# A change to a kernel

A Trainium2 kernel in raw Bass. Each change is traced through the code before it is run; then its result is given, and at the end why.

## The inputs

From the reference program:

~~~python
D_MODEL = 1024
BATCH = 1
SEQ = 1024
DEPTH = 2
DEC_BATCH = 8
DEC_SEQ = 4
PAST_LEN = 8192
PAGE_SIZE = 128
MIX_WIDTH = D_MODEL
MLA_DIM = MIX_WIDTH // 2
RWKV_DIM = MIX_WIDTH // 4
CONV_DIM = MIX_WIDTH - MLA_DIM - RWKV_DIM
MLA_HEADS = 8
MLA_V_DIM = MLA_DIM // MLA_HEADS
MLA_NOPE_DIM = 64
MLA_ROPE_DIM = 32
MLA_Q_RANK = 192
MLA_KV_RANK = 128
ROPE_THETA = 10000.0
ATTN_SCALE = (MLA_NOPE_DIM + MLA_ROPE_DIM) ** -0.5
Q_BLOCK = 128
RWKV_HEAD_DIM = 64
RWKV_HEADS = RWKV_DIM // RWKV_HEAD_DIM
DECAY_LORA = 64
ICLR_LORA = 64
GATE_LORA = 128
GN_EPS = 64e-5
CONV_WIDTH = 3
MLA_PROJ = MLA_Q_RANK + MLA_KV_RANK + MLA_ROPE_DIM
RWKV_PROJ = 3 * RWKV_DIM + DECAY_LORA + ICLR_LORA + GATE_LORA
CONV_PROJ = 3 * CONV_DIM
IN_COLS = MLA_PROJ + RWKV_PROJ + CONV_PROJ
N_GROUPS = 4
EXPERTS_PER_GROUP = 8
N_EXPERTS = N_GROUPS * EXPERTS_PER_GROUP
TOP_K = 2
EXPERT_FF = 256
MOE_BLOCK = 128
ALPHA = (2 * DEPTH) ** 0.25
BETA = (8 * DEPTH) ** -0.25
LN_EPS = 1e-5
RMS_EPS = 1e-6
~~~

The reference program's inputs, by name, type and shape:

~~~text
x_prompt: float32 [1, 1024, 1024]
x_sample: float32 [8, 4, 1024]
cache_ckv: float32 [2, 640, 128, 128]
cache_krope: float32 [2, 640, 128, 32]
state_wkv: float32 [2, 8, 4, 64, 64]
state_shift: float32 [2, 8, 1024]
state_conv: float32 [2, 8, 2, 256]
page_table: int32 [8, 64]
ln_in_g: float32 [1024]
ln_in_b: float32 [1024]
w_in: float32 [2, 1024, 2144]
g_qn: float32 [2, 192]
w_uq: float32 [2, 192, 8, 96]
g_kvn: float32 [2, 128]
w_uk: float32 [2, 128, 8, 64]
w_uv: float32 [2, 128, 8, 64]
mu_shift: float32 [2, 1024]
w0: float32 [2, 256]
w_decay: float32 [2, 64, 256]
a0: float32 [2, 256]
w_iclr: float32 [2, 64, 256]
w_gate_out: float32 [2, 128, 256]
k_k: float32 [2, 256]
k_a: float32 [2, 256]
r_k: float32 [2, 4, 64]
lnx_g: float32 [2, 256]
lnx_b: float32 [2, 256]
conv_w: float32 [2, 3, 256]
w_out: float32 [2, 1024, 1024]
ln1_g: float32 [2, 1024]
ln1_b: float32 [2, 1024]
w_group_router: float32 [2, 1024, 4]
b_group_router: float32 [2, 4]
w_expert_router: float32 [2, 1024, 32]
b_expert_router: float32 [2, 32]
w_exp_gate: float32 [2, 32, 1024, 256]
w_exp_up: float32 [2, 32, 1024, 256]
w_exp_down: float32 [2, 32, 256, 1024]
ln2_g: float32 [2, 1024]
ln2_b: float32 [2, 1024]
~~~

## The kernel

This version passes the check below. Parts that the changes do not touch are left out, as marked.

~~~python
from contextlib import ExitStack
import math
import numpy as np
import concourse.bass as bass
from concourse import mybir
F32 = mybir.dt.float32
I32 = mybir.dt.int32
ACT = mybir.ActivationFunctionType
ALU = mybir.AluOpType
AX = mybir.AxisListType
ds = bass.ds
L, D, P = 2, 1024, 128
SEQ, NB, NT = 1024, 8, 4
NPT = SEQ // P
TILES = NPT + 1
WS = NB * NT
TOK = SEQ + WS
# ... lines 18 to 24 left out
RH = 4
# ... lines 26 to 37 stand in the diff
DECAY = -0.5 * float(np.exp(-0.5))
# ... lines 39 to 43 left out
C_ID, C_ONES, C_LT = 0, 128, 256
C_MP, C_MS = 384, 384 + 5 * 64
C_EYE = C_MS + 5 * 32
C_HSEL = C_EYE + 64
C_SEL4 = C_HSEL + 2
C_NEWM = C_SEL4 + 32
C_ROWM = C_NEWM + NB * WS
C_REV = C_ROWM + NB
# ... lines 52 to 73 stand in the diff
R_GQ, R_GKV, R_LXG, R_LXB, R_BR = 0, 192, 320, 576, 832
R_END = 868
def constants():
# ... lines 77 to 82 left out
    for base, chunk in ((C_MP, 64), (C_MS, NT)):
# ... lines 84 to 101 left out
    c[:, C_REV:C_REV + NE] = NE - np.arange(NE)
    tok = i[:, None] + P * np.arange(TILES)[None, :]
# ... lines 104 to 113 stand in the diff
    return c
def rope_tables():
    pos = np.concatenate([np.arange(SEQ), 8192 + np.arange(WS) % NT]).astype(np.float32)
# ... lines 117 to 128 left out
        self.sem, self.count, self.made = sem, {}, 0
    def plan(self, stage, steps):
        for s in steps:
            assert (stage, s) not in self.count, (stage, s)
            self.count[stage, s] = len(self.count) + 1
    def at(self, stage, step):
        return self.count[stage, step]
    def mark(self, stage, step):
        self.made += 1
        assert self.count[stage, step] == self.made, (stage, step, self.count[stage, step], self.made)
        return 1
# ... lines 140 to 168 left out
def plan(T):
    heads = range(NH)
    T["dve"].plan("init", ["zero", "idx"])
    for l in range(L + 1):
# ... lines 173 to 220 left out
        for i in range(NPT + 1):
            if i:
                two = i > 4
# ... lines 224 to 232 left out
        for n in range(TILES):
# ... lines 234 to 241 left out
            if n == TILES - 1:
                T["dve"].plan(("route", l), ["E6"])
# ... lines 244 to 264 stand in the diff
            return ctx.enter_context(nc.semaphore(name))
        T = {n: Track(sem(n + "_done")) for n in "pe act dve pool pe_a act_a dve_a pool_a pe_b act_b dve_b pe_s act_s dve_s".split()}
        plan(T)
        pe_m, act_m, dve_m, pool_m, pe_a, act_a, dve_a, pool_a, pe_b, act_b, dve_b, pe_s, act_s, dve_s = T.values()
        three, four = range(3), range(4)
        consts_in, zero_out = sem("consts_in"), sem("zero_out")
        x_in, y_out, ya_in = ([sem(f"{n}{u}") for u in three] for n in ("x_in", "y_out", "ya_in"))
# ... lines 272 to 275 left out
        mixA_out, mixS_out, mixC_out = sem("mixA_out"), sem("mixS_out"), sem("mixC_out")
        ckv_in, kr_in = [sem(f"ckv_in{u}") for u in four], [sem(f"kr_in{u}") for u in range(2)]
        rcst_in, w_out_s, ln1_in, mixT_in, hx_in, x_out = sem("rcst_in"), sem("w_out_s"), sem("ln1_in"), [sem(f"mixT_in{u}") for u in three], [sem(f"hx_in{u}") for u in three], sem("x_out")
        xb_in, yb_out = [sem("xb_in0"), sem("xb_in1")], sem("yb_out")
        guA_in, dnA_in = ([sem(f"{n}A_in{u}") for u in range(A_SLOTS)] for n in ("gu", "dn"))
        guB_in, dnB_in = ([sem(f"{n}B_in{u}") for u in range(B_SLOTS)] for n in ("gu", "dn"))
        def sb(name, shape, dt=F32, scope=ctx):
            return scope.enter_context(nc.sbuf_tensor(name, shape, dt))
        cst = sb("cst", [P, C_END])
        ident, ones = cst[:, C_ID:C_ID + P], cst[:, C_ONES:C_ONES + P]
        vec, vech, omu = sb("vec", [P, V_END]), sb("vech", [P, 6]), sb("omu", [P, 8])
        rows = sb("rows", [P, R_END])
# ... lines 288 to 290 left out
        snmx, sneg, sden, sdn = sb("snmx", [32, 8]), sb("sneg", [P, 4]), sb("sden", [P, 8]), sb("sdn", [32, 8])
# ... lines 292 to 299 stand in the diff
            c_a, c_b, c_x, c_h = ([sb(f"c_{n}{u}", [P, D], scope=s) for u in three] for n in "abxh")
            lnr = sb("lnr", [P, 2 * D], scope=s)
# ... lines 302 to 327 left out
        with ExitStack() as s:
            w_out = sb("w_out", [P, 8, D], scope=s)
            o_mixT, o_h = ([sb(f"o_{n}{u}", [P, D], scope=s) for u in three] for n in ("mixT", "h"))
# ... lines 331 to 347 stand in the diff
        yt, yt2 = grams[:, 0:256], grams[:, 256:512]
# ... lines 349 to 367 left out
        ps = ctx.enter_context(nc.psum_tensor("ps", [P, 4096], F32))
        pA, pB, pC, pD = (ps[:, 1024 * k:1024 * k + 1024] for k in range(4))
        bank = [ps[:, 512 * k:512 * k + 512] for k in range(8)]
        K, Q = bank[:4], bank[4:]
# ... lines 372 to 374 left out
        def bc(t, shape):
            return t.unsqueeze(len(shape) - 1).to_broadcast(shape)
# ... lines 377 to 386 left out
        xd, mixd, ybd, pd, pm = (scratch[n] for n in ("xd", "mixd", "ybd", "pd", "pm"))
        block = ctx.enter_context(nc.Block())
        @block.sync
        def _(sp):
            def load_layer(l):
                if l:
                    sp.wait_ge(pe_a.sem, pe_a.at(("a", l - 1, NPT - 1), "mixT"))
                    sp.wait_ge(dve_a.sem, dve_a.at(("a", l - 1, NPT - 1), "yn"))
# ... lines 395 to 402 stand in the diff
            def load_state(l):
                for dst, src in ((vec[:], "vec"), (shp[:].rearrange("p f t -> p (f t)"), "shp"), (cvs[:], "cvs")):
                    sp.dma_start(dst, a[src][l]).then_inc(state_in, 16)
# ... lines 406 to 414 stand in the diff
                if l:
# ... lines 416 to 430 left out
            def load_tile(l, i):
                n = l * TILES + (0 if i == NPT else i + 1)
                W = WS if i == NPT else P
                before = None if n == 0 else ("a", l, i - 1) if 0 < i < NPT else ("a", l, NPT) if i == 0 else ("a", l - 1, NPT - 1)
# ... lines 435 to 466 left out
            def begin_output(l):
# ... lines 468 to 476 left out
                for k in range(1, 7):
                    sp.dma_start(w_out[:, k, :], a["w_out"][l][:, D * k:D * k + D]).then_inc(w_out_s, 16)
# ... lines 479 to 482 left out
                sp.dma_start(mixed(i)[:, 4:8, :W], mixC[:, :, :W]).then_inc(mixC_out, 16)
# ... lines 484 to 489 stand in the diff
                if l == 0:
                    load_norm(0)
                    load_state(0)
# ... lines 493 to 539 left out
                for n, i in enumerate(OUT_ORDER):
# ... lines 541 to 546 left out
                    if i == NPT - 1:
                        store_mixA(l, NPT - 1)
                        sp.wait_ge(mixA_out, 16 * NPT * (l + 1))
# ... lines 550 to 553 left out
                    if n >= 3:
# ... lines 555 to 567 stand in the diff
            sp.wait_ge(st_out, 96 * L)
        @block.gpsimd
        def _(pool):
# ... lines 571 to 607 left out
            def later_pages(l, b):
                k = ("satt", l, b)
                if b:
                    pool.wait_ge(pe_b.sem, pe_b.at(("att", l, b - 1), f"pt7.{int(b > 4)}"))
                pages(l, b, 3)
                pool.wait_ge(dve_b.sem, dve_b.at(k, "r0"))
# ... lines 614 to 650 stand in the diff
            def gather(l, t):
                if t >= 3:
                    pool.wait_ge(dve_m.sem, dve_m.at(("norm", l, t - 3), "v"))
                for k, c in enumerate((c_a, c_b)):
                    pool.indirect_dma_start(c[t % 3][:], None, ybd[:], bass.IndirectOffsetOnAxis(ap=dga[:, TILES * k + t:TILES * k + t + 1], axis=0)).then_inc(ya_in[t % 3], 16)
            for t in range(TILES):
                ln_root(("norm", 0, t))
            for l in range(L):
# ... lines 659 to 664 left out
                for i in range(NPT):
# ... lines 666 to 669 left out
                        key_root(l, i + 1)
# ... lines 671 to 702 stand in the diff
                    ln_root(("norm", l + 1, t))
# ... lines 704 to 706 left out
        def _(pe):
            def tr(out, in_, w=P):
                s = w if isinstance(w, slice) else slice(0, w)
                return pe.transpose(out, in_, ident[s, s])
            def mm(out, lhsT, rhs, start, stop):
                return pe.matmul(out, lhsT, rhs, start=start, stop=stop, skip_group_check=True)
            def transposed_rows(l, t):
                W = P if t < NPT else WS
                pe.wait_ge(dve_m.sem, dve_m.at(("norm", l, t), "x"))
# ... lines 716 to 722 stand in the diff
                m.then_inc(pe_m.sem, pe_m.mark(("proj", l), f"h{t}"))
            def feature(l, g, f):
# ... lines 725 to 729 left out
                if f == 0:
                    pe.wait_ge(act_m.sem, act_m.at(("proj", l), f"h{4 * g + 3}"))
# ... lines 732 to 736 left out
            def latent_rows(l, t):
# ... lines 738 to 744 stand in the diff
# ... lines 745 to 748 left out
            def sample_features(l):
                pe.wait_ge(act_m.sem, act_m.at(("proj", l), "h8"))
                pe.wait_ge(act_m.sem, act_m.at(("proj", l), f"F1.{NF - 2}"))
# ... lines 752 to 816 left out
                    pe.wait_ge(dve_a.sem, dve_a.at(self.k, "rows"))
# ... lines 818 to 1099 left out
                        pe.wait_ge(dve_b.sem, dve_b.at(("att", self.l, self.b - 1), "a"))
# ... lines 1101 to 1300 left out
                    m.then_inc(pe_m.sem, pe_m.mark(("lg", l, n), "xT"))
# ... lines 1302 to 1308 left out
                    m.then_inc(pe_m.sem, pe_m.mark(("lg", l, n), "lg"))
            def last_slot(l, w, t):
# ... lines 1311 to 1347 left out
                rank, chosen, before = Q[0], r_t[4], flat(r_sum)
                pe.wait_ge(dve_m.sem, dve_m.at(("route", l), "E6"))
# ... lines 1350 to 1353 left out
                pe.wait_ge(dve_m.sem, dve_m.at(("route", l), "E7"))
                mm(rank[:, 8 * NE:9 * NE], cst[:, C_LT:C_LT + P], chosen[:, 8 * NE:9 * NE], True, False)
                mm(rank[:, 8 * NE:9 * NE], ones, before[:, 8 * NE:9 * NE], False, True)
                mm(rank[:, 7 * NE:8 * NE], ones, before[:, 7 * NE:8 * NE], True, False)
                mm(Q[1][:, 64:64 + NE], ones, before[:, 7 * NE:8 * NE], True, False)
# ... lines 1359 to 1366 stand in the diff
                        pe.wait_ge(dve_m.sem, dve_m.at(("route", l), f"oh{c // 8}"))
# ... lines 1368 to 1394 stand in the diff
                    for c in range(2):
                        m = tr(pC[:, c * P:c * P + P], hid[:, c * P:c * P + P])
                    m.then_inc(pe_m.sem, pe_m.mark(k, f"hT{p}"))
                def dn(p, at):
                    pe.wait_ge(act_m.sem, act_m.at(k, f"hT{p}"))
# ... lines 1400 to 1428 stand in the diff
                sample_tile(l)
# ... lines 1430 to 1435 left out
        def _(act):
            def cp(out, in_):
                return act.activation(out, in_, ACT.Copy)
# ... lines 1439 to 1658 left out
                    act.wait_ge(pe_b.sem, pe_b.at(self.k, "R"))
# ... lines 1660 to 1799 left out
                    act.wait_ge(pe_m.sem, pe_m.at(("lg", l, n), "xT"))
# ... lines 1801 to 1803 left out
                    act.wait_ge(pe_m.sem, pe_m.at(("lg", l, n), "lg"))
# ... lines 1805 to 1834 left out
            def output(l):
                k = ("route", l)
                act.wait_ge(dve_m.sem, dve_m.at(k, "E8"))
                act.activation(r_g[:, 0:36], r_g[:, 0:36], ACT.Exp).then_inc(act_m.sem, act_m.mark(k, "e1"))
# ... lines 1839 to 1847 stand in the diff
                def hT(p):
                    act.wait_ge(pe_m.sem, pe_m.at(k, f"hT{p}"))
# ... lines 1850 to 1876 stand in the diff
# ... lines 1877 to 1893 left out
        def _(dve):
            def tt(out, x, y, op):
                return dve.tensor_tensor(out, x, y, op)
# ... lines 1897 to 1936 left out
            def shift_feature(l, g, f):
                n = g * NF + f
                src, dst = bank[4 + n % 2], stage[n % 4]
# ... lines 1940 to 2286 left out
                    dve.wait_ge(act_b.sem, act_b.at(self.k, "R"))
# ... lines 2288 to 2480 left out
            def choose(l, m, n, step=None):
# ... lines 2482 to 2485 left out
                best, one, two, last = (s[:, TILES * k + i:TILES * k + i + w] for k in range(4))
# ... lines 2487 to 2533 left out
                    done.then_inc(dve_m.sem, dve_m.mark(("route", l), step))
# ... lines 2535 to 2553 left out
                        dve.wait_ge(pe_m.sem, pe_m.at(("lg", l, n - 1), "xT"))
# ... lines 2555 to 2566 left out
            def last_slot(l, w, t):
# ... lines 2568 to 2577 left out
                total = K[3][0:8, P:2 * P]
# ... lines 2579 to 2605 left out
# ... lines 2606 to 2667 stand in the diff
                dve.tensor_reduce(s0, g4, AX.X, ALU.add)
# ... lines 2669 to 2674 left out
                tt(gates[:, 0, :], s2, cst[:, C_VALID:C_VALID + TILES], ALU.mult)
# ... lines 2676 to 2693 stand in the diff
                    dve.wait_ge(act_m.sem, act_m.at(k, f"gu{p}"))
                    dve.scalar_tensor_tensor(gt[:], gt[:], 1.0, pB[:, 0:256], ALU.add, ALU.mult)
                    dve.drain()
# ... lines 2697 to 2711 stand in the diff
            dve.tensor_scalar(flat_idx, flat_idx, 8.0, None, ALU.mult)
            dve.tensor_copy(erow[:], cst[:, C_ROW:C_ROW + 1])
            dve.drain()
            dve.tensor_scalar(flat_idx, flat_idx, cst[:, C_PMOD:C_PMOD + 1], None, ALU.add).then_inc(dve_m.sem, dve_m.mark("init", "idx"))
# ... lines 2716 to 2728 left out
def layout(I):
    g = {k: np.asarray(v) for k, v in I.items()}
    A = {}
# ... lines 2732 to 2762 left out
    A["shp"] = sh.reshape(L, P, -1)
    cv = np.zeros((L, P, 2, NB, 6), np.float32)
# ... lines 2765 to 2771 stand in the diff
    A["cache_kr"] = g["cache_krope"].reshape(L * POOL * 8, KP * RR)
    pages = np.repeat(g["page_table"].reshape(NB * 4, 16), 8, axis=1).T
# ... lines 2774 to 2777 left out
OUTS = {"y": (TILES * P, D), "ckv": (L * TOK, KR), "kr": (L * TOK, RR), "wkv_p": (L, P, 128), "sh_p": (L, P, 8), "cv_p": (L, P, 2, 2),
        "sh_s": (L, P, 256), "wkv_s": (L, P, 1024), "cv_s": (L, P, 96)}
def kernel(**inputs):
# ... lines 2781 to 2786 left out
    scratch = {n: nc.dram_tensor(n, s, t).ap() for n, s, t in
# ... lines 2788 to 2791 left out
    R = {n: np.asarray(r["out_" + n]) for n in OUTS}
# ... lines 2793 to 2807 left out
    return tuple(np.ascontiguousarray(v) for v in out)
~~~

## The check

Each version is built for the chip and then run in the instruction-level simulator with its race detector on. The run must end, and the outputs must be finite and agree with the reference within bounds. A version can fail by a data race, a semaphore race, a deadlock, NaN or inf, wrong values, a read of memory that it has not written, or a refusal by the build. The simulator fills memory that was never written with NaN and refuses most reads of bytes that still belong to an earlier tile.

## Change 1, to the kernel above

~~~diff
--- before.py
+++ after.py
@@ -26,12 +26,12 @@
 SCALE = (64 + 32) ** -0.5
 ALPHA = (2 * L) ** 0.25
 NE, FF, BLK = 32, 256, 64
-NBLK = -(-TOK * 2 // BLK) - 1 + NE
-NPAIR = NBLK // 2
-CAP = NBLK * BLK
-A_SLOTS, B_SLOTS = 2, 4
-SLOT, SLOT0 = 6144, 0
+assert (2 * TOK - 2) // BLK <= NE
+CAP = NE * P
+SLOT, A_PLACES, B_PLACES = 6144, (2, 3), (4, 5, 6, 0, 1)
+A_SLOTS, B_SLOTS = len(A_PLACES), len(B_PLACES)
 SKIP = L * NE * P
+NOROW = 2048
 BIG = 1e30
 LOW = -3e38
 KP = 16
@@ -52,22 +52,23 @@
 C_VALID = C_REV + NE
 C_PMOD = C_VALID + TILES
 C_MH = C_PMOD + 1
-C_OWNA, C_OWNB, C_PREVB = (C_MH + 1 + NPAIR * k for k in range(3))
-C_ROW = C_PREVB + NPAIR
+C_OWN, C_TO_A = C_MH + 1, C_MH + 1 + NE
+C_ROW = C_TO_A + NE
 C_SEG = C_ROW + 1
 C_SEG4 = C_SEG + 2 * P
-C_END = C_SEG4 + WS
-Q_COL, Q_PAIR, Q_BLK = 0, P, P + NPAIR + 1
+C_QUAD = C_SEG4 + WS
+C_END = C_QUAD + 1
 NCB = -(-TOK // BLK)
-Q_TOK = Q_BLK + NCB
+Q_COL, Q_BLK, Q_FIRST = 0, P, P + NCB - 1
+Q_TOK = Q_FIRST + NE
 Q_END = Q_TOK + 2 * TILES
 def routing_constants():
     c = np.zeros((P, Q_END), np.float32)
-    c[:, Q_COL:Q_COL + P] = np.arange(P) - P
-    c[:, Q_PAIR:Q_PAIR + NPAIR + 1] = P * np.arange(NPAIR + 1)
-    c[:, Q_BLK:Q_BLK + NCB] = BLK * np.arange(NCB)
+    c[:, Q_COL:Q_COL + P] = np.arange(P)
+    c[:, Q_BLK:Q_BLK + NCB - 1] = BLK * np.arange(1, NCB)
+    c[:, Q_FIRST:Q_FIRST + NE] = P * np.arange(NE)
     tok = np.arange(P)[:, None] + P * np.arange(TILES)[None]
-    c[:, Q_TOK:Q_END] = np.tile(np.where(tok < TOK, tok, 0), (1, 2))
+    c[:, Q_TOK:Q_END] = np.tile(tok - NOROW, (1, 2))
     return c
 V_MU, V_W0, V_A0, V_KK, V_KA, V_RK, V_CW = 0, 8, 10, 12, 14, 16, 18
 V_END = 24
@@ -104,10 +105,9 @@
     c[:, C_VALID:C_VALID + TILES] = tok < TOK
     c[:, C_PMOD] = i % 8
     c[:, C_MH] = -0.5
-    pair = np.arange(NPAIR)
-    c[:, C_OWNA:C_OWNA + NPAIR] = SLOT0 + SLOT * (pair % A_SLOTS)
-    c[:, C_OWNB:C_OWNB + NPAIR] = SLOT0 + SLOT * (A_SLOTS + pair % B_SLOTS)
-    c[:, C_PREVB:C_PREVB + NPAIR] = SLOT0 + SLOT * (A_SLOTS + (pair - 1) % B_SLOTS)
+    in_b, in_a = (SLOT * np.array([places[e % len(places)] for e in range(NE)]) for places in (B_PLACES, A_PLACES))
+    c[:, C_OWN:C_OWN + NE], c[:, C_TO_A:C_TO_A + NE] = in_b, in_a - in_b
+    c[:, C_QUAD] = 4 * NOROW + i // 32
     c[:, C_ROW] = i
     c[:, C_SEG:C_SEG + 2 * P] = np.arange(2 * P) % CH != 0
     c[:, C_SEG4:C_SEG4 + WS] = np.arange(WS) % NT != 0
@@ -244,21 +244,19 @@
             T["dve"].plan(("out", l, n), ["h1", "v", "x"])
             T["pool"].plan(("out", l, n), ["rstd"])
         T["pe"].plan(("lg", l, NPT), ["xT", "lg"])
-        T["pe"].plan(("route", l), ["rank", "be", "part", "ids"])
+        T["pe"].plan(("route", l), ["rank", "part", "ids"])
         T["act"].plan(("route", l), ["e1", "e2"])
-        T["dve"].plan(("route", l), ["E7", "E8", "diag", "rows", "oh0", "oh1", "part", "ids"])
-        T["pe"].plan(("moe", l), ["xT0", "gu0", "xT1"])
-        T["act"].plan(("moe", l), ["xT0", "gu0", "xT1"])
-        T["dve"].plan(("moe", l), ["hid0"])
-        for p in range(NPAIR):
-            T["pe"].plan(("moe", l), ([f"dn{p - 1}"] if p else []) + [f"hT{p}"] + ([f"gu{p + 1}"] if p + 1 < NPAIR else []) +
-                         ([f"xT{p + 2}"] if p + 2 < NPAIR else []))
-            T["act"].plan(("moe", l), ([f"dn{p - 1}"] if p else []) + [f"hT{p}"] + ([f"gu{p + 1}"] if p + 1 < NPAIR else []) +
-                          ([f"xT{p + 2}"] if p + 2 < NPAIR else []))
-            T["dve"].plan(("moe", l), ([f"yb{p - 1}"] if p else []) + ([f"hid{p + 1}"] if p + 1 < NPAIR else []))
-        T["pe"].plan(("moe", l), [f"dn{NPAIR - 1}"])
-        T["act"].plan(("moe", l), [f"dn{NPAIR - 1}"])
-        T["dve"].plan(("moe", l), [f"yb{NPAIR - 1}"])
+        T["dve"].plan(("route", l), ["E7", "E8", "oh0", "oh1", "part", "ids", "rows"])
+        T["pe"].plan(("moe", l), ["gu0"])
+        T["act"].plan(("moe", l), ["gu0"])
+        T["dve"].plan(("moe", l), ["xT0", "xT1", "hid0", "xT2"])
+        for p in range(NE):
+            T["pe"].plan(("moe", l), ([f"dn{p - 1}"] if p else []) + [f"hT{p}"] + ([f"gu{p + 1}"] if p + 1 < NE else []))
+            T["act"].plan(("moe", l), ([f"dn{p - 1}"] if p else []) + [f"hT{p}"] + ([f"gu{p + 1}"] if p + 1 < NE else []))
+            T["dve"].plan(("moe", l), ([f"yb{p - 1}"] if p else []) + ([f"hid{p + 1}"] if p + 1 < NE else []) + ([f"xT{p + 3}"] if p + 3 < NE else []))
+        T["pe"].plan(("moe", l), [f"dn{NE - 1}"])
+        T["act"].plan(("moe", l), [f"dn{NE - 1}"])
+        T["dve"].plan(("moe", l), [f"yb{NE - 1}"])
 def build(nc, a, o, scratch):
     with ExitStack() as ctx:
         def sem(name):
@@ -292,8 +290,8 @@
         smg, sdg, fade = sb("smg", [P, 5, 5]), sb("sdg", [P, 4]), sb("fade", [P, 4])
         pidx = sb("pidx", [P, 2, 32], I32)
         dga = sb("dga", [P, 2 * TILES], I32)
-        idall = sb("idall", [P, NPAIR], I32)
-        rowA, rowB, offA = sb("rowA", [P, NPAIR], I32), sb("rowB", [P, NPAIR], I32), sb("offA", [1, NPAIR], I32)
+        idall = sb("idall", [P, 4 * NE], I32)
+        rowA, offA = sb("rowA", [P, NE], I32), sb("offA", [1, NE], I32)
         erow = sb("erow", [P, 1])
         bns, lnt = sb("bns", [P, 2, 12]), sb("lnt", [P, 2, 4])
         with ExitStack() as s:
@@ -331,17 +329,18 @@
             o_x, o_xT, lnr1 = sb("o_x", [P, D], scope=s), sb("o_xT", [P, D], scope=s), sb("lnr1", [P, 2 * D], scope=s)
             wr, lg = sb("wr", [P, 8, 36], scope=s), sb("lg", [P, TILES, 36], scope=s)
             r_t = [sb(f"r_t{k}", [P, 288], scope=s) for k in range(12)]
-            r_pos, r_cnt, r_be = sb("r_pos", [P, 6 * TILES], scope=s), sb("r_cnt", [P, NE, NCB], scope=s), sb("r_be", [64, 64], scope=s)
-            r_page, r_col = sb("r_page", [P, 2 * TILES, NPAIR + 1], scope=s), sb("r_col", [P, 2 * TILES, P], scope=s)
-            r_own, rcst = sb("r_own", [P, 2 * TILES, NPAIR], scope=s), sb("rcst", [P, Q_END], scope=s)
+            r_pos, r_cnt, r_n64 = sb("r_pos", [P, 14 * TILES], scope=s), sb("r_cnt", [P, NE, NCB], scope=s), sb("r_n64", [P, 2 * TILES, NCB - 1], scope=s)
+            r_k, r_col = sb("r_k", [P, 2 * TILES, NE], scope=s), sb("r_col", [P, 2 * TILES, P], scope=s)
+            r_own, rcst = sb("r_own", [P, 2 * TILES, NE], scope=s), sb("rcst", [P, Q_END], scope=s)
             r_e, r_sum = sb("r_e", [P, 2, TILES * NE], scope=s), sb("r_sum", [P, TILES, NE], scope=s)
-            r_part, r_g = sb("r_part", [P, P], scope=s), sb("r_g", [P, 36 + 5 * TILES], scope=s)
+            r_who = sb("r_who", [P, NE, NE], scope=s)
+            r_part, r_g = sb("r_part", [P, 4 * P], scope=s), sb("r_g", [P, 36 + 5 * TILES], scope=s)
         with ExitStack() as s:
             xb = [sb(f"xb{k}", [P, D], scope=s) for k in range(2)]
-            xbT, yb = sb("xbT", [P, D], scope=s), sb("yb", [P, D], scope=s)
+            xbT, yb = [sb(f"xbT{k}", [P, D], scope=s) for k in range(2)], sb("yb", [P, D], scope=s)
             gt, hid, hidT = (sb(n, [P, 256], scope=s) for n in ("gt", "hid", "hidT"))
             w_slots = sb("w_slots", [P, (A_SLOTS + B_SLOTS) * SLOT], scope=s)
-        wA, wB = ([w_slots[:, SLOT * k:SLOT * k + SLOT] for k in r] for r in (range(A_SLOTS), range(A_SLOTS, A_SLOTS + B_SLOTS)))
+        wA, wB = ([w_slots[:, SLOT * k:SLOT * k + SLOT] for k in places] for places in (A_PLACES, B_PLACES))
         X = [grams[:, 512 * k:512 * k + 512].rearrange("p (h t) -> p h t", h=4) for k in range(10)]
         gD, gDT, gX, gXT, gN, gM, gB, gK, gR, gRT = X
         wukT = grams[0:64, 0:8 * KR]
@@ -395,8 +394,7 @@
                     sp.wait_ge(st_out, 96 * l)
                     sp.wait_ge(act_s.sem, act_s.at(("sfin", l - 1), "a"))
                     sp.wait_ge(dve_b.sem, dve_b.at(("att", l - 1, NPT - 1), "a"))
-                if l:
-                    load_state(l)
+                    sp.wait_ge(pe_m.sem, pe_m.at(("moe", l - 1), f"dn{NE - 1}"))
                 for dst, src in ((flat(wuqn), "wuqn"), (flat(wuqr), "wuqr"), (wuk[:], "wuk"), (wuv[:], "wuv"),
                                  (wlora[:], "wlora"), (wgate[:], "wgate")):
                     sp.dma_start(dst, a[src][l]).then_inc(w_mix_in, 16)
@@ -406,9 +404,9 @@
                 sp.dma_start(rows[:], a["rows"][l:l + 1].to_broadcast([P, R_END])).then_inc(state_in, 16)
             def load_norm(l):
                 if l:
-                    sp.wait_ge(act_m.sem, act_m.at(("moe", l - 1), f"dn{NPAIR - 1}"))
-                    sp.wait_ge(dve_m.sem, dve_m.at(("moe", l - 1), f"yb{NPAIR - 1}"))
-                    sp.wait_ge(yb_out, 16 * NPAIR * l)
+                    sp.wait_ge(act_m.sem, act_m.at(("moe", l - 1), f"dn{NE - 1}"))
+                    sp.wait_ge(dve_m.sem, dve_m.at(("moe", l - 1), f"yb{NE - 1}"))
+                    sp.wait_ge(yb_out, 16 * NE * l)
                 gb = ("ln_in", 0) if l == 0 else ("ln2", l - 1)
                 sp.dma_start(lnr[:], a[gb[0]][gb[1]:gb[1] + 1].to_broadcast([P, 2 * D])).then_inc(lnr_in, 16)
             def load_w_in(l):
@@ -484,6 +482,33 @@
             def store_mixA(l, i):
                 sp.wait_ge(dve_b.sem, dve_b.at(("att", l, i), "a"))
                 sp.dma_start(mixed(i)[:, 0:4, :], mixA[:]).then_inc(mixA_out, 16)
+            def load_gu(l, e):
+                sp.dma_start(wB[e % B_SLOTS][:, 0:4096], a["w_gu"][l * NE + e]).then_inc(guB_in[e % B_SLOTS], 16)
+            def load_dn(l, e):
+                sp.dma_start(wB[e % B_SLOTS][:, 4096:SLOT], a["w_dn"][l * NE + e]).then_inc(dnB_in[e % B_SLOTS], 16)
+            def first_experts(l):
+                sp.wait_ge(pe_b.sem, pe_b.at(("att", l, NPT - 1), "R"))
+                sp.wait_ge(act_b.sem, act_b.at(("att", l, NPT - 1), "R"))
+                sp.wait_ge(dve_b.sem, dve_b.at(("att", l, NPT - 1), "a"))
+                sp.wait_ge(mixA_out, 16 * NPT * (l + 1))
+                for e in three:
+                    load_gu(l, e)
+                    load_dn(l, e)
+                sp.wait_ge(pe_m.sem, pe_m.at(("out", l, TILES - 1), "q1"))
+                load_gu(l, 3)
+                load_dn(l, 3)
+                sp.wait_ge(pe_m.sem, pe_m.at(("lg", l, TILES - 1), "lg"))
+                sp.wait_ge(x_out, 16 * TILES * (l + 1))
+                load_gu(l, 4)
+                load_dn(l, 4)
+            def later_experts(l):
+                for e in range(B_SLOTS, NE):
+                    sp.wait_ge(pe_m.sem, pe_m.at(("moe", l), f"gu{e - B_SLOTS}"))
+                    load_gu(l, e)
+                    sp.wait_ge(pe_m.sem, pe_m.at(("moe", l), f"dn{e - B_SLOTS}"))
+                    load_dn(l, e)
+                    if e == 16 and l + 1 < L:
+                        load_state(l + 1)
             sp.dma_start(cst[:], a["cst"]).then_inc(consts_in, 16)
             sp.dma_start(flat(pidx), a["pidx"]).then_inc(consts_in, 16)
             for l in range(L):
@@ -555,13 +580,12 @@
                         sp.wait_ge(dve_m.sem, dve_m.at(("out", l, n - 3), "x"))
                     sp.dma_start(o_h[u][:], y_dram[i * P:i * P + P]).then_inc(hx_in[u], 16)
                 sp.dma_start(rcst[:], a["rcst"]).then_inc(rcst_in, 16)
-                sp.wait_ge(dve_m.sem, dve_m.at(("route", l), "rows"))
-                if l + 1 < L:
-                    sp.wait_ge(act_m.sem, act_m.at(("moe", l), "dn8"))
-                    load_layer(l + 1)
+                first_experts(l)
+                later_experts(l)
                 load_norm(l + 1)
                 if l + 1 < L:
                     load_w_in(l + 1)
+                    load_layer(l + 1)
             for u in three:
                 sp.wait_ge(y_out[u], 16 * 3 * (L + 1))
             sp.wait_ge(rows_out, 32 * TILES * L)
@@ -614,37 +638,22 @@
                 ropes(l, b, 2)
                 pool.wait_ge(dve_b.sem, dve_b.at(k, "r1"))
                 ropes(l, b, 3)
+            x_quarters = xd.rearrange("t (r c) -> (t r) c", r=4)
             def rows_in(l, p):
-                if p >= NPAIR:
-                    return
                 if p >= 2:
-                    pool.wait_ge(pe_m.sem, pe_m.at(("moe", l), f"xT{p - 2}"))
-                pool.indirect_dma_start(xb[p % 2][:], None, xd[:], bass.IndirectOffsetOnAxis(ap=idall[:, p:p + 1], axis=0)).then_inc(xb_in[p % 2], 16)
+                    pool.wait_ge(dve_m.sem, dve_m.at(("moe", l), f"xT{p - 2}"))
+                for q in four:
+                    pool.indirect_dma_start(xb[p % 2][:, 256 * q:256 * q + 256], None, x_quarters, bass.IndirectOffsetOnAxis(ap=idall[:, NE * q + p:NE * q + p + 1], axis=0),
+                                            bounds_check=4 * TOK - 1, oob_is_err=False).then_inc(xb_in[p % 2], 16)
             def fetch(dst, src, row, p, in_):
                 pool.indirect_dma_start(dst, None, src, bass.IndirectOffsetOnAxis(ap=row[:, p:p + 1], axis=0),
                                         bounds_check=SKIP - 1, oob_is_err=False).then_inc(in_, 16)
             w_gu, w_dn = (a[w].rearrange("e p n -> (e p) n") for w in ("w_gu", "w_dn"))
-            def guB(l, p):
-                if p >= NPAIR:
-                    return
-                if p >= B_SLOTS:
-                    pool.wait_ge(pe_m.sem, pe_m.at(("moe", l), f"gu{p - B_SLOTS + 1}"))
-                fetch(wB[p % B_SLOTS][:, 0:4096], w_gu, rowB, p, guB_in[p % B_SLOTS])
             def guA(l, p):
-                if p >= NPAIR:
-                    return
                 if p >= A_SLOTS:
                     pool.wait_ge(pe_m.sem, pe_m.at(("moe", l), f"gu{p - A_SLOTS}"))
                 fetch(wA[p % A_SLOTS][:, 0:4096], w_gu, rowA, p, guA_in[p % A_SLOTS])
-            def dnB(l, p):
-                if p >= NPAIR:
-                    return
-                if p >= B_SLOTS:
-                    pool.wait_ge(pe_m.sem, pe_m.at(("moe", l), f"dn{p - B_SLOTS + 1}"))
-                fetch(wB[p % B_SLOTS][:, 4096:SLOT], w_dn, rowB, p, dnB_in[p % B_SLOTS])
             def dnA(l, p):
-                if p >= NPAIR:
-                    return
                 if p >= A_SLOTS:
                     pool.wait_ge(pe_m.sem, pe_m.at(("moe", l), f"dn{p - A_SLOTS}"))
                 fetch(wA[p % A_SLOTS][:, 4096:SLOT], w_dn, rowA, p, dnA_in[p % A_SLOTS])
@@ -671,32 +680,20 @@
                     head_root(l, i)
                 for i in range(TILES):
                     ln_root(("out", l, i))
-                pool.wait_ge(dve_m.sem, dve_m.at(("route", l), "rows"))
-                guB(l, 0)
-                guA(l, 0)
                 pool.wait_ge(dve_m.sem, dve_m.at(("route", l), "ids"))
                 pool.wait_ge(x_out, 16 * TILES * (l + 1))
                 rows_in(l, 0)
+                pool.wait_ge(dve_m.sem, dve_m.at(("route", l), "rows"))
+                guA(l, 0)
                 rows_in(l, 1)
-                guB(l, 1)
                 guA(l, 1)
-                dnB(l, 0)
                 dnA(l, 0)
-                guB(l, 2)
-                dnB(l, 1)
-                dnA(l, 1)
-                rows_in(l, 2)
-                guA(l, 2)
-                guB(l, 3)
-                rows_in(l, 3)
-                for c in range(NPAIR):
-                    dnB(l, c + 2)
-                    if c:
-                        dnA(l, c + 1)
-                    guB(l, c + 4)
-                    guA(l, c + 3)
-                    rows_in(l, c + 4)
-                pool.wait_ge(yb_out, 16 * NPAIR * (l + 1))
+                for p in range(2, NE):
+                    rows_in(l, p)
+                    guA(l, p)
+                    dnA(l, p - 1)
+                dnA(l, NE - 1)
+                pool.wait_ge(yb_out, 16 * NE * (l + 1))
                 for t in three:
                     gather(l + 1, t)
                 for t in range(TILES):
@@ -716,7 +713,7 @@
                 if t >= 2:
                     pe.wait_ge(act_m.sem, act_m.at(("proj", l), f"h{t - 2}"))
                 elif l:
-                    pe.wait_ge(act_m.sem, act_m.at(("moe", l - 1), f"dn{NPAIR - 1}"))
+                    pe.wait_ge(act_m.sem, act_m.at(("moe", l - 1), f"dn{NE - 1}"))
                 at = 1024 * (t % 2)
                 for k in range(8):
                     m = tr(ps[:, at + k * P:at + k * P + W], c_h[t % 3][:W, k * P:k * P + P], W)
@@ -738,7 +735,7 @@
                 if t >= 2:
                     pe.wait_ge(act_m.sem, act_m.at(("proj", l), f"M{t - 2}"))
                 elif l:
-                    pe.wait_ge(dve_m.sem, dve_m.at(("moe", l - 1), f"yb{NPAIR - 1}"))
+                    pe.wait_ge(dve_m.sem, dve_m.at(("moe", l - 1), f"yb{NE - 1}"))
                 W = P if t < NPT else WS
                 if t == 0:
                     pe.wait_ge(w_in_s[4], 16 * (l + 1))
@@ -1359,8 +1356,6 @@
                 pe.wait_ge(dve_m.sem, dve_m.at(("route", l), "E8"))
                 mm(rank[:, 7 * NE:8 * NE], cst[:, C_LT:C_LT + P], chosen[:, 7 * NE:8 * NE], False, True)
                 mm(Q[1][:, 64:64 + NE], ones, chosen[:, 7 * NE:8 * NE], False, True).then_inc(pe_m.sem, pe_m.mark(("route", l), "rank"))
-                pe.wait_ge(dve_m.sem, dve_m.at(("route", l), "diag"))
-                mm(Q[1][:, 0:64], ones[0:64], r_be[:], True, True).then_inc(pe_m.sem, pe_m.mark(("route", l), "be"))
                 for c in range(2 * TILES):
                     g = 32 * (c % 4)
                     if c in (0, 8):
@@ -1368,27 +1363,21 @@
                     m = mm(Q[2][g:g + 32, 0:P], r_own[:, c, :], r_col[:, c, :], c < 4, c >= 2 * TILES - 4)
                 m.then_inc(pe_m.sem, pe_m.mark(("route", l), "part"))
                 pe.wait_ge(dve_m.sem, dve_m.at(("route", l), "part"))
-                mm(Q[3][:, 0:NPAIR], r_part[:], cst[:, C_SEL4:C_SEL4 + 32], True, True).then_inc(pe_m.sem, pe_m.mark(("route", l), "ids"))
+                for q in four:
+                    m = mm(Q[3][:, 32 * q:32 * q + 32], r_part[:, P * q:P * q + P], cst[:, C_SEL4:C_SEL4 + 32], True, True)
+                m.then_inc(pe_m.sem, pe_m.mark(("route", l), "ids"))
             def experts(l):
                 k = ("moe", l)
-                def xT(p):
-                    pe.wait_ge(xb_in[p % 2], 16 * (l * (NPAIR // 2) + p // 2 + 1))
-                    if p:
-                        pe.wait_ge(act_m.sem, act_m.at(k, f"xT{p - 1}"))
-                    else:
-                        pe.wait_ge(dve_m.sem, dve_m.at(("route", l), "ids"))
-                    for c in range(8):
-                        m = tr(pA[:, c * P:c * P + P], xb[p % 2][:, c * P:c * P + P])
-                    m.then_inc(pe_m.sem, pe_m.mark(k, f"xT{p}"))
                 def slot_of(p):
                     return pe.value_load(offA[0:1, p:p + 1], min_val=0, max_val=(A_SLOTS + B_SLOTS - 1) * SLOT)
                 def gu(p, at):
-                    pe.wait_ge(act_m.sem, act_m.at(k, f"xT{p}"))
-                    pe.wait_ge(guB_in[p % B_SLOTS], 16 * (l * (NPAIR // B_SLOTS) + p // B_SLOTS + 1))
-                    pe.wait_ge(guA_in[p % A_SLOTS], 16 * (l * (NPAIR // A_SLOTS) + p // A_SLOTS + 1))
+                    pe.wait_ge(dve_m.sem, dve_m.at(k, f"xT{p}"))
+                    pe.wait_ge(guB_in[p % B_SLOTS], 16 * (l * len(range(p % B_SLOTS, NE, B_SLOTS)) + p // B_SLOTS + 1))
+                    pe.wait_ge(guA_in[p % A_SLOTS], 16 * (l * (NE // A_SLOTS) + p // A_SLOTS + 1))
+                    x = xbT[p % 2]
                     for c in range(8):
-                        mm(pB[64:128, 0:512], xbT[:, c * P + 64:c * P + P], wB[p % B_SLOTS][:, 512 * c:512 * c + 512], c == 0, c == 7)
-                        m = mm(pB[0:64, 0:512], xbT[:, c * P:c * P + 64], w_slots[:, ds(at + 512 * c, 512)], c == 0, c == 7)
+                        mm(pB[64:128, 0:512], x[:, c * P + 64:c * P + P], wB[p % B_SLOTS][:, 512 * c:512 * c + 512], c == 0, c == 7)
+                        m = mm(pB[0:64, 0:512], x[:, c * P:c * P + 64], w_slots[:, ds(at + 512 * c, 512)], c == 0, c == 7)
                     m.then_inc(pe_m.sem, pe_m.mark(k, f"gu{p}"))
                 def hT(p):
                     pe.wait_ge(dve_m.sem, dve_m.at(k, f"hid{p}"))
@@ -1400,29 +1389,26 @@
                     if p:
                         pe.wait_ge(act_m.sem, act_m.at(k, f"dn{p - 1}"))
                         pe.wait_ge(dve_m.sem, dve_m.at(k, f"yb{p - 1}"))
-                    pe.wait_ge(dnB_in[p % B_SLOTS], 16 * (l * (NPAIR // B_SLOTS) + p // B_SLOTS + 1))
-                    pe.wait_ge(dnA_in[p % A_SLOTS], 16 * (l * (NPAIR // A_SLOTS) + p // A_SLOTS + 1))
+                    pe.wait_ge(dnB_in[p % B_SLOTS], 16 * (l * len(range(p % B_SLOTS, NE, B_SLOTS)) + p // B_SLOTS + 1))
+                    pe.wait_ge(dnA_in[p % A_SLOTS], 16 * (l * (NE // A_SLOTS) + p // A_SLOTS + 1))
                     for q in range(2):
                         for c in range(2):
                             w = 4096 + 1024 * c + 512 * q
                             mm(pD[64:128, 512 * q:512 * q + 512], hidT[:, c * P + 64:c * P + P], wB[p % B_SLOTS][:, w:w + 512], c == 0, c == 1)
                             m = mm(pD[0:64, 512 * q:512 * q + 512], hidT[:, c * P:c * P + 64], w_slots[:, ds(at + w, 512)], c == 0, c == 1)
                     m.then_inc(pe_m.sem, pe_m.mark(k, f"dn{p}"))
-                xT(0)
+                pe.wait_ge(dve_m.sem, dve_m.at(("route", l), "rows"))
                 at = slot_of(0)
                 gu(0, at)
-                xT(1)
-                for p in range(NPAIR):
+                for p in range(NE):
                     if p:
                         dn(p - 1, slot_of(p - 1))
-                    if p + 1 < NPAIR:
+                    if p + 1 < NE:
                         at = slot_of(p + 1)
                     hT(p)
-                    if p + 1 < NPAIR:
+                    if p + 1 < NE:
                         gu(p + 1, at)
-                    if p + 2 < NPAIR:
-                        xT(p + 2)
-                dn(NPAIR - 1, slot_of(NPAIR - 1))
+                dn(NE - 1, slot_of(NE - 1))
             pe.wait_ge(consts_in, 32)
             for l in range(L):
                 project(l)
@@ -1839,9 +1825,6 @@
                 act.activation(r_g[:, 72:81], r_g[:, 72:81], ACT.Exp).then_inc(act_m.sem, act_m.mark(k, "e2"))
             def experts(l):
                 k = ("moe", l)
-                def xT(p):
-                    act.wait_ge(pe_m.sem, pe_m.at(k, f"xT{p}"))
-                    cp(xbT[:], pA).then_inc(act_m.sem, act_m.mark(k, f"xT{p}"))
                 def gu(p):
                     act.wait_ge(pe_m.sem, pe_m.at(k, f"gu{p}"))
                     act.activation(gt[:], pB[:, 0:256], ACT.Tanh, scale=0.5).then_inc(act_m.sem, act_m.mark(k, f"gu{p}"))
@@ -1850,27 +1833,23 @@
                     cp(hidT[:], pC[:, 0:256]).then_inc(act_m.sem, act_m.mark(k, f"hT{p}"))
                 def dn(p):
                     act.wait_ge(pe_m.sem, pe_m.at(k, f"dn{p}"))
-                    act.wait_ge(yb_out, 16 * (l * NPAIR + p))
+                    act.wait_ge(yb_out, 16 * (l * NE + p))
                     cp(yb[:, 512:1024], pD[:, 512:1024]).then_inc(act_m.sem, act_m.mark(k, f"dn{p}"))
                 def store(p):
                     act.wait_ge(dve_m.sem, dve_m.at(k, f"yb{p}"))
                     act.wait_ge(act_m.sem, act_m.at(k, f"dn{p}"))
                     act.dma_start(ybd[p * P:p * P + P], yb[:]).then_inc(yb_out, 16)
-                xT(0)
                 gu(0)
-                xT(1)
-                for p in range(NPAIR):
+                for p in range(NE):
                     if p:
                         dn(p - 1)
                     hT(p)
                     if p:
                         store(p - 1)
-                    if p + 1 < NPAIR:
+                    if p + 1 < NE:
                         gu(p + 1)
-                    if p + 2 < NPAIR:
-                        xT(p + 2)
-                dn(NPAIR - 1)
-                store(NPAIR - 1)
+                dn(NE - 1)
+                store(NE - 1)
                 for t in three:
                     load_x(l + 1, t)
             for t in three:
@@ -2606,62 +2585,59 @@
             def route(l):
                 k_ = ("route", l)
                 total = Q[1][:, 64:64 + NE]
-                nb, end, first_row = (r_t[10][:, NE * k:NE * k + NE] for k in range(3))
-                ended, blk = r_t[8][0:64, 0:NE], r_t[8][0:64, NE:NE + 1]
                 choose(l, 7, 8, "E7")
                 choose(l, 8, 9, "E8")
+                dve.memset(xb[0][:], 0.0)
+                dve.memset(xb[1][:], 0.0)
                 dve.wait_ge(rcst_in, 16 * (l + 1))
+                more, till, free, nth = (r_t[10][:, NE * k:NE * k + NE] for k in range(4))
+                before, spot = (r_t[11][:, NE * k:NE * k + NE] for k in range(2))
+                k_of, n64, base, late, col, page, left = (r_pos[:, 2 * TILES * k:2 * TILES * k + 2 * TILES] for k in range(7))
+                spots = r_e[:].rearrange("p k (i e) -> p (k i) e", e=NE)
+                wide, blocks = [P, 2 * TILES, NE], rcst[:, Q_BLK:Q_BLK + NCB - 1]
+                def by_expert(x):
+                    return x.unsqueeze(1).to_broadcast(wide)
                 dve.wait_ge(pe_m.sem, pe_m.at(k_, "rank"))
-                tt(r_cnt[:], bc(total, [P, NE, NCB]), rcst[:, Q_BLK:Q_BLK + NCB].unsqueeze(1).to_broadcast([P, NE, NCB]), ALU.is_gt)
-                dve.drain()
-                dve.tensor_reduce(nb, r_cnt[:], AX.X, ALU.add)
-                dve.drain()
-                dve.tensor_tensor_scan(end, ones[:, 0:NE], nb, 0.0, ALU.mult, ALU.add)
-                dve.drain()
-                tt(first_row, end, nb, ALU.subtract)
-                dve.tensor_scalar(ended, end[0:64], cst[0:64, C_ROW:C_ROW + 1], None, ALU.is_le)
-                dve.drain()
-                dve.tensor_scalar(first_row, first_row, float(BLK), None, ALU.mult)
-                dve.tensor_reduce(blk, ended, AX.X, ALU.add)
-                dve.drain()
-                dst = r_t[9][:].rearrange("p (i e) -> p i e", i=TILES)
-                tt(dst, Q[0][:, 0:TILES * NE].rearrange("p (i e) -> p i e", i=TILES), first_row.unsqueeze(1).to_broadcast([P, TILES, NE]), ALU.add)
-                dve.tensor_scalar(r_be[:], ident[0:64, 0:64], blk, None, ALU.mult).then_inc(dve_m.sem, dve_m.mark(k_, "diag"))
-                dve.drain()
-                spots = r_e[:].rearrange("p k (i e) -> p k i e", e=NE)
-                tt(spots, spots, dst.unsqueeze(1).to_broadcast([P, 2, TILES, NE]), ALU.mult)
-                dve.drain()
-                pos, page, col = (r_pos[:, 2 * TILES * k:2 * TILES * k + 2 * TILES] for k in range(3))
-                dve.tensor_reduce(pos, r_e[:].rearrange("p k (i e) -> p (k i) e", e=NE), AX.X, ALU.add)
-                dve.wait_ge(pe_m.sem, pe_m.at(k_, "be"))
-                be = r_t[11][:, 0:NBLK]
-                dve.tensor_copy(be, Q[1][:, 0:NBLK])
-                dve.drain()
-                eA, eB = (be.rearrange("p (j two) -> p j two", two=2)[:, :, k] for k in range(2))
-                sameB, sameP, own, t_a, t_b, t_c = (r_t[11][:, NBLK + NPAIR * k:NBLK + NPAIR * k + NPAIR] for k in range(6))
-                tt(r_page[:], bc(pos, [P, 2 * TILES, NPAIR + 1]), rcst[:, Q_PAIR:Q_PAIR + NPAIR + 1].unsqueeze(1).to_broadcast([P, 2 * TILES, NPAIR + 1]), ALU.is_ge)
-                tt(sameB, eA, eB, ALU.is_equal)
-                dve.memset(sameP[:, 0:1], 0.0)
-                tt(sameP[:, 1:], eA[:, 1:], eB[:, :NPAIR - 1], ALU.is_equal)
-                dve.tensor_scalar(t_b, eB, float(NE), float(SKIP), ALU.is_ge, ALU.mult)
-                dve.scalar_tensor_tensor(t_a, eB, float(P), erow[:].to_broadcast([P, NPAIR]), ALU.mult, ALU.add)
-                dve.drain()
-                tt(own, sameB, sameP, ALU.max)
-                tt(rowB[:], t_a, t_b, ALU.add)
-                dve.tensor_reduce(page, r_page[:], AX.X, ALU.add)
-                dve.scalar_tensor_tensor(t_c, eA, float(P), erow[:].to_broadcast([P, NPAIR]), ALU.mult, ALU.add)
-                dve.drain()
-                tt(sameP, own, sameB, ALU.subtract)
-                dve.scalar_tensor_tensor(rowA[:], own, float(SKIP), t_c, ALU.mult, ALU.add).then_inc(dve_m.sem, dve_m.mark(k_, "rows"))
-                dve.scalar_tensor_tensor(col, page, -float(P), pos, ALU.mult, ALU.add)
-                tt(r_own[:], r_page[:, :, 0:NPAIR], r_page[:, :, 1:NPAIR + 1], ALU.subtract)
-                dve.drain()
-                tt(r_own[:], r_own[:], bc(rcst[:, Q_TOK:Q_END], [P, 2 * TILES, NPAIR]), ALU.mult)
+                tt(r_k[:].rearrange("p (k i) e -> p k i e", k=2), r_e[:].rearrange("p k (i e) -> p k i e", e=NE),
+                   Q[0][:, 0:TILES * NE].rearrange("p (i e) -> p i e", i=TILES).unsqueeze(1).to_broadcast([P, 2, TILES, NE]), ALU.mult)
+                tt(r_cnt[:, :, 0:NCB - 2], bc(total, [P, NE, NCB - 2]), blocks[:, 1:].unsqueeze(1).to_broadcast([P, NE, NCB - 2]), ALU.is_gt)
+                dve.drain()
+                dve.tensor_reduce(k_of, r_k[:], AX.X, ALU.add)
+                dve.tensor_reduce(more, r_cnt[:, :, 0:NCB - 2], AX.X, ALU.add)
+                dve.tensor_scalar(free, total, float(BLK), None, ALU.is_le)
+                dve.drain()
+                tt(r_n64[:], bc(k_of, [P, 2 * TILES, NCB - 1]), blocks.unsqueeze(1).to_broadcast([P, 2 * TILES, NCB - 1]), ALU.is_ge)
+                dve.tensor_tensor_scan(till, ones[:, 0:NE], more, 0.0, ALU.mult, ALU.add)
+                dve.tensor_tensor_scan(nth, ones[:, 0:NE], free, 0.0, ALU.mult, ALU.add)
+                dve.drain()
+                dve.tensor_reduce(n64, r_n64[:], AX.X, ALU.add)
+                tt(before, till, more, ALU.subtract)
+                tt(spot, nth, free, ALU.mult)
+                dve.drain()
+                tt(r_k[:], spots, by_expert(before), ALU.mult)
+                dve.tensor_scalar(spot, spot, 1.0, None, ALU.add)
+                dve.tensor_scalar(late, n64, 2.0, None, ALU.is_ge)
+                dve.scalar_tensor_tensor(col, n64, -float(BLK), k_of, ALU.mult, ALU.add)
+                dve.tensor_scalar(page, n64, 0.0, float(BLK), ALU.is_equal, ALU.mult)
+                dve.drain()
+                dve.tensor_reduce(base, r_k[:], AX.X, ALU.add)
+                tt(col, col, page, ALU.add)
+                dve.tensor_scalar(left, late, -1.0, 1.0, ALU.mult, ALU.add)
+                dve.drain()
+                tt(base, base, n64, ALU.add)
+                tt(spots, spots, bc(left, wide), ALU.mult)
+                dve.drain()
+                tt(base, base, late, ALU.mult)
+                dve.drain()
+                tt(r_k[:], by_expert(spot), bc(base, wide), ALU.is_equal)
+                dve.drain()
+                tt(spots, spots, r_k[:], ALU.add)
+                dve.drain()
+                tt(r_own[:], spots, bc(rcst[:, Q_TOK:Q_END], wide), ALU.mult)
                 for k, (c, e) in enumerate(((0, 8), (8, 2 * TILES))):
                     tt(r_col[:, c:e, :], bc(col[:, c:e], [P, e - c, P]), rcst[:, Q_COL:Q_COL + P].unsqueeze(1).to_broadcast([P, e - c, P]), ALU.is_equal)\
                         .then_inc(dve_m.sem, dve_m.mark(k_, f"oh{k}"))
-                dve.tensor_copy(dga[:], pos)
-                dve.tensor_scalar(erow[:], erow[:], float(NE * P), None, ALU.add)
+                tt(r_who[:], till.unsqueeze(1).to_broadcast([P, NE, NE]), bc(nth, [P, NE, NE]), ALU.is_lt)
                 g4 = r_g[:, 0:36].rearrange("p (i g) -> p i g", g=4)
                 s0, s1, s2, s3, s4 = (r_g[:, 36 + 9 * k:45 + 9 * k] for k in range(5))
                 dve.wait_ge(act_m.sem, act_m.at(k_, "e2"))
@@ -2676,18 +2652,25 @@
                 dve.drain()
                 tt(gates[:, 1, :], gates[:, 0, :], s4, ALU.mult)
                 dve.wait_ge(pe_m.sem, pe_m.at(k_, "part"))
-                dve.tensor_copy(r_part[:], Q[2][:, 0:P]).then_inc(dve_m.sem, dve_m.mark(k_, "part"))
-                dve.tensor_scalar(own, own, -1.0, 1.0, ALU.mult, ALU.add)
-                dve.drain()
-                tt(own, own, cst[:, C_OWNA:C_OWNA + NPAIR], ALU.mult)
-                tt(sameB, sameB, cst[:, C_OWNB:C_OWNB + NPAIR], ALU.mult)
-                tt(sameP, sameP, cst[:, C_PREVB:C_PREVB + NPAIR], ALU.mult)
-                dve.drain()
-                tt(own, own, sameB, ALU.add)
-                dve.drain()
-                tt(offA[:], own[0:1], sameP[0:1], ALU.add)
+                dve.tensor_copy(r_part[:].rearrange("p (q r t) -> p q r t", q=4, r=4), Q[2][:, 0:P].rearrange("p (q t) -> p q t", q=4).unsqueeze(2).to_broadcast([P, 4, 4, 32])).then_inc(dve_m.sem, dve_m.mark(k_, "part"))
+                tt(r_k[:], spots, by_expert(rcst[:, Q_FIRST:Q_FIRST + NE]), ALU.mult)
+                who, has = (r_t[9][:, NE * k:NE * k + NE] for k in range(2))
+                dve.tensor_reduce(who, r_who[:], AX.X, ALU.add)
+                dve.tensor_scalar(has, nth, till[:, NE - 1:NE], None, ALU.is_le)
+                dve.drain()
                 dve.wait_ge(pe_m.sem, pe_m.at(k_, "ids"))
-                dve.tensor_copy(idall[:], Q[3][:, 0:NPAIR]).then_inc(dve_m.sem, dve_m.mark(k_, "ids"))
+                dve.tensor_scalar(idall[:], Q[3][:, 0:4 * NE], 4.0, cst[:, C_QUAD:C_QUAD + 1], ALU.mult, ALU.add).then_inc(dve_m.sem, dve_m.mark(k_, "ids"))
+                dve.tensor_reduce(page, r_k[:], AX.X, ALU.add)
+                tt(has, has, free, ALU.mult)
+                dve.scalar_tensor_tensor(who, who, float(P), erow[:].to_broadcast([P, NE]), ALU.mult, ALU.add)
+                dve.drain()
+                tt(dga[:], page, col, ALU.add)
+                tt(nth, has, cst[:, C_TO_A:C_TO_A + NE], ALU.mult)
+                dve.tensor_scalar(has, has, -float(SKIP), float(SKIP), ALU.mult, ALU.add)
+                dve.tensor_scalar(erow[:], erow[:], float(NE * P), None, ALU.add)
+                dve.drain()
+                tt(offA[:], nth[0:1], cst[0:1, C_OWN:C_OWN + NE], ALU.add)
+                tt(rowA[:], who, has, ALU.add).then_inc(dve_m.sem, dve_m.mark(k_, "rows"))
             def experts(l):
                 k = ("moe", l)
                 def hidden(p, step):
@@ -2697,15 +2680,25 @@
                     dve.scalar_tensor_tensor(hid[:], gt[:], 0.5, pB[:, 256:512], ALU.mult, ALU.mult).then_inc(dve_m.sem, dve_m.mark(k, step))
                 def rows_of(p):
                     dve.wait_ge(pe_m.sem, pe_m.at(k, f"dn{p}"))
-                    dve.wait_ge(yb_out, 16 * (l * NPAIR + p))
+                    dve.wait_ge(yb_out, 16 * (l * NE + p))
                     dve.tensor_copy(yb[:, 0:512], pD[:, 0:512]).then_inc(dve_m.sem, dve_m.mark(k, f"yb{p}"))
+                def xT(p):
+                    dve.wait_ge(xb_in[p % 2], 64 * (l * (NE // 2) + p // 2 + 1))
+                    if p >= 2:
+                        dve.wait_ge(pe_m.sem, pe_m.at(k, f"gu{p - 2}"))
+                    dve.transpose(xbT[p % 2][:].rearrange("p (c i t) -> p i c t", c=8, i=4), xb[p % 2][:].rearrange("p (i c t) -> p i c t", c=8, i=4)).then_inc(dve_m.sem, dve_m.mark(k, f"xT{p}"))
+                xT(0)
+                xT(1)
                 hidden(0, "hid0")
-                for p in range(NPAIR):
+                xT(2)
+                for p in range(NE):
                     if p:
                         rows_of(p - 1)
-                    if p + 1 < NPAIR:
+                    if p + 1 < NE:
                         hidden(p + 1, f"hid{p + 1}")
-                rows_of(NPAIR - 1)
+                    if p + 3 < NE:
+                        xT(p + 3)
+                rows_of(NE - 1)
             dve.memset(stage[4][:], 0.0).then_inc(dve_m.sem, dve_m.mark("init", "zero"))
             dve.wait_ge(consts_in, 32)
             flat_idx = flat(pidx)
@@ -2765,7 +2758,7 @@
     cv[..., 0:2] = g["state_conv"].reshape(L, NB, 2, 2, P).transpose(0, 4, 3, 1, 2)
     A["cvs"] = cv.reshape(L, P, -1)
     A["stS"] = g["state_wkv"].reshape(L, NB, 2, 2, 64, 64).transpose(0, 3, 5, 1, 2, 4).reshape(L, P, -1)
-    A["w_gu"] = np.concatenate([w.reshape(L * NE, 8, P, FF).transpose(0, 2, 1, 3) for w in
+    A["w_gu"] = np.concatenate([w.reshape(L * NE, 4, 8, 32, FF).transpose(0, 1, 3, 2, 4).reshape(L * NE, P, 8, FF) for w in
                                 (g["w_exp_gate"], g["w_exp_up"])], -1).reshape(L * NE, P, 4096)
     A["w_dn"] = g["w_exp_down"].reshape(L * NE, 2, P, D).transpose(0, 2, 1, 3).reshape(L * NE, P, 2048)
     A["cache_ckv"] = g["cache_ckv"].reshape(L * POOL * 8, KP * KR)
~~~

### Trace

1. The hunks in order.
   - Constants: one page per expert (32 pages, CAP 4096). `A_PLACES` is (2, 3) and `B_PLACES` is (4, 5, 6, 0, 1).
   - `C_OWN`, `C_TO_A` and `C_QUAD` are new, and the routing constants are rebuilt.
   - Plans: PE and ACT lose xT, DVE gains it, and "rows" comes last in the route.
   - Buffers: `idall` is [P,128], `r_k`, `r_n64` and `r_who` are new, `xbT` is doubled, and `w_slots` has seven places.
   - SP: `load_state` leaves `load_layer`. `first_experts` and `later_experts` are new, and `load_layer(l + 1)` moves last.
   - Pool: quarter gathers with bounds, and A weights only.
   - PE: "be" goes, four id matmuls are added, and gu reads `xbT[p % 2]`.
   - ACT: no xT.
   - DVE: new routing, `memset` of `xb`, and a DVE transpose.
   - Host: `w_gu` rows are permuted.

2. Does the transpose match the weights? `r_part` repeats each group of 32 slots four times, and `C_QUAD` adds i//32. So xb[32r+t, 256q+32c+u] holds x[token of slot 32q+t, 256r+32c+u]. Swapping t and u within each 32×32 block and writing as (c i t) gives xbT[32r+u, 128c+32q+t]. The host reshape (4, 8, 32) with transpose (0,1,3,2,4) puts feature 256r+32c+u at partition 32r+u, chunk c. They agree.

3. Are the indices right? An owned slot gives 4(tok−2048)+8192+r = 4tok+r. An empty slot gives 8192+r, above 4·1056−1 = 4223, and is skipped. Skipped rows get no data from the gather, but `dve.memset(xb[0][:], 0.0)` and its twin precede "ids", which pool awaits. Stale rows in later trips are finite.

4. Routing by hand.
   - Rank 10: n64=0, col 10+64=74, a B row. Rank 70: n64=1, col 6, an A row of its own page.
   - Rank 130: n64=2, late. Its base is before+2. The first free expert has nth 1 and spot 2, so it matches when before=0. Rank 200 gives base 3 and takes the second.
   - A non-free expert has spot 1, which never equals a late base (at least 2) or an early base (0).
   - `who` counts till<nth, which is the expert owning that overflow.
   - With `has`=1, `offA` becomes the A place. Otherwise `rowA` gets +8192, is skipped by `SKIP - 1`, and `offA` is the B place.
   - `blocks[1:]` has 15 entries, matching NCB−2 with NCB=17. Values are correct, and each DVE read-after-write pair has a drain between.

5. Do the marks and waits form a cycle? DVE does xT0, xT1, hid0, xT2; then at p=0 hid1, xT3; at p=15 yb14, hid16, xT18; at p=31 only yb30, then yb31. The plan has that order.
   - xT3 waits gu1, and gu1 follows hT0, which needs hid0.
   - Pool `rows_in(2)` waits xT0, `guA(2)` waits gu0 and `dnA(2)` waits dn0; none depends on later pool work.
   - SP at e=5 waits gu0 and dn0, and at e=31 waits gu26 and dn26. No cycle appears.

6. Semaphore counts. `xb_in` rises 64 per load, and each reload follows a full wait. B slots 0 and 1 take 7 loads per layer and the others 6; `len(range(p % B_SLOTS, NE, B_SLOTS))` gives those. A reload follows the PE mark of the previous consumer, which had already awaited the full count.

7. Overlay of the expert region. xb 8 KiB, xbT 8, yb 4 and the three small buffers 3 place `w_slots` at 23552 bytes. Place 0 is 23552–48128, place 1 ends at 72704, place 3 ends at 121856 and place 6 at 195584.
   - In the output scope `w_out` ends at 32768, `o_mixT` at 45056, `o_h` at 57344 and `lnr1` at 73728.
   - The router tensors end near 118356, counting only printed buffers in their printed order. They lie in places 2 and 3, which pool fills only after "rows". Places 4 to 6 lie above them.
   - The SBUF total cannot be formed, since persistent and mixing lines are left out.

8. Is place 0 loaded too early? Expert 3 waits `("out", l, TILES - 1), "q1"`, and its bytes touch `o_h[0]` (45056–48128), last used by n=6. The PE wait lines for the outputs are left out. The load of n=8 already waits for x of n=5, while x of n=6 must come from PE's own chain. This stays open but is plausible. Place 1 waits on the last "lg" and on `x_out`, which covers `o_x`, `o_xT` and `lnr1`.

9. PSUM. gu writes banks 2 and 3 after xT0 and "rows". hT uses Q[0], and dn uses Q[2] and Q[3], whose DVE readers finish by "ids". `gu(p + 1)` follows `hT(p)`, which waits for `hid{p}`, so pB is free. The four id groups are sequential closed groups on disjoint columns, so clearing `has_written` bits, as the Trainium skill's PSUM page describes, harms nothing.

10. End of layer. `load_norm` waits for act dn31, dve yb31 and every `yb_out`, so the following w_in and layer loads find the places free. Pool's gathers also wait for `yb_out`.

11. The moved `load_state`. Before, `load_layer(l)` ran `sp.wait_ge(st_out, 96 * l)`, the sfin wait and the att wait, and only then `load_state(l)`. Now `if e == 16 and l + 1 < L: load_state(l + 1)` runs after pe dn11, with no printed wait for `st_out` ahead of it. It writes `vec`, `shp`, `cvs` and `rows`. Compute readers of layer 0 feed the output phase and so are ordered.
   - What of DMA readers? Six stores per layer raise `st_out`. One is cv_s, shape (P, 96), exactly the size of `cvs` (2·8·6), which the host fills only in columns 0:2 of 6. That shape suggests the store reads `cvs` itself.
   - The Trainium skill's DMA page says that the ordering a kernel author has between two DMAs is the completion semaphore. The printed `st_out` waits are now in `load_layer(1)`, after this load, and at the end.
   - PE's dn11 awaits no state store in printed lines. The store lines, and any wait in `begin_output`, are left out.

12. The same question reaches `first_experts`. It fills places 4 to 6 after the prompt attention waits and `mixA_out`, with no `st_out` wait of its own; whether state buffers lie there is left out.

13. Weighing. Routing arithmetic, layout, marks and counts hold. The fault met first, if any, is the layer-1 reload of `cvs` against the layer-0 store counted on `st_out`: if nothing orders the two, a race detector reports them whatever the timing. Its source line is unseen, so a pass remains quite possible. The forecast leans narrowly to a data race.

Verdict before the run: it fails with a data race (chance of passing: 49 in 100).

### Result

The version passed the check. It also gave the right result on a Trainium2 chip.

## Why change 1 passed

A near version failed with a data race:

~~~text
RaceCondition: Single-core race (core 0)
WRITE(w_slots) without proper synchronization with prior op READ(o_mixT2) which is PE instruction #5296, but this WRITE is only synchronized with PE instructions through #5287. The current op is SDMA packets on HWDGE queue of SP (qSPDynamicHW) engines 0,1,2,3,4,5,6,7,8,9,10,11,12,13,14,15 (#173 on engine 0).
Prior Instruction I-9579 :  PE Matmult wait:S[dve_done]>=66 out=[dt.float32@ps_set:[[4096, 128], [1, 512]]] in=[dt.float32@w_out_set:[[8192, 128], [1, 512]], dt.float32@o_mixT2_set:[[1024, 128], [1, 128]]] start_tensor_calc=True stop_tensor_calc=False tile_size=(128, 128) tile_position=(0, 0) 
[cut]
~~~

From that version to this one:

~~~diff
--- before.py
+++ after.py
@@ -495,8 +495,8 @@
                     load_gu(l, e)
                     load_dn(l, e)
-                sp.wait_ge(pe_m.sem, pe_m.at(("out", l, NPT - 1), "q1"))
+                sp.wait_ge(pe_m.sem, pe_m.at(("out", l, TILES - 1), "q1"))
                 load_gu(l, 3)
                 load_dn(l, 3)
-                sp.wait_ge(pe_m.sem, pe_m.at(("lg", l, NPT), "lg"))
+                sp.wait_ge(pe_m.sem, pe_m.at(("lg", l, TILES - 1), "lg"))
                 sp.wait_ge(x_out, 16 * TILES * (l + 1))
                 load_gu(l, 4)
@@ -2658,4 +2658,5 @@
                 dve.tensor_reduce(who, r_who[:], AX.X, ALU.add)
                 dve.tensor_scalar(has, nth, till[:, NE - 1:NE], None, ALU.is_le)
+                dve.drain()
                 dve.wait_ge(pe_m.sem, pe_m.at(k_, "ids"))
                 dve.tensor_scalar(idall[:], Q[3][:, 0:4 * NE], 4.0, cst[:, C_QUAD:C_QUAD + 1], ALU.mult, ALU.add).then_inc(dve_m.sem, dve_m.mark(k_, "ids"))
~~~

The place most easily broken is expert 3, whose weights `first_experts` loads into place 0 before the router has finished. By the printed shapes, `w_slots` starts 23552 bytes into its scope, so place 0 spans 23552–48128. In the output scope `w_out` fills 0–32768 and `o_mixT2` 40960–45056. Both are operands of the output matmuls.

There are nine output tiles, n = 0 to 8, and the last uses buffer 8 % 3 = 2. The line that protects it is `sp.wait_ge(pe_m.sem, pe_m.at(("out", l, TILES - 1), "q1"))`. The near version waited for `NPT - 1`, that is n = 7. Its message names exactly this pair: a `w_slots` write by an SP DMA, ordered with PE only through #5287, against PE #5296 reading `o_mixT2` and `w_out`.

The code's order of marks decides the case: a wait on tile 7's mark covers nothing PE issues for tile 8. The edit from `NPT` to `TILES - 1` in the "lg" wait changes no value, since both are 8. The third edit, a `dve.drain()` before the DVE wait for "ids", does not touch the PE and SP pair that the message names. For the remaining overlays, place 1 waits for the last "lg" and `x_out`, and places 2 and 3 are filled by Pool after "rows". This version passed both check and chip; no chip result of the near version is shown.

The trace in hindsight. Step 11 produced the wrong forecast. From the moved `load_state(l + 1)` and the match of 96 elements between `cv_s` and `cvs`, it assumed a store reading `cvs` that nothing orders. No printed line shows that source, and the pass shows no unordered pair there. Step 13 then gave this guess the verdict.

Step 8 reached the real place but tested only `o_h[0]` and left the point "open but plausible". Step 7 already had `w_out` ending at 32768 and `o_mixT` at 45056, both inside place 0's 23552–48128. Following tile 8 would have named `o_mixT[2]` and the matmul weights as the last reads, and the quoted `TILES - 1` wait as the line that closes them. Step 9 says that gu writes banks 2 and 3, but both of its matmuls write `pB[..., 0:512]`, which is bank 2 alone; its conclusion stands. Step 10 is consistent with the pass. The routing, semaphore counts and byte sums of steps 4, 6 and 7 recount correctly.

To carry over. When weights are prefetched into bytes that an earlier phase still uses, list every operand overlapping each place and check that the wait names the last tile that reads it. A shape match alone does not establish which buffer a store reads.
